# A change to a kernel

A Trainium2 kernel in raw Bass. Each change is traced through the code before it is run; then its result is given, and at the end why.

## The inputs

From the reference program:

~~~python
D_MODEL = 1024
BATCH = 1
SEQ = 128
DEPTH = 1
DEC_BATCH = 1
DEC_SEQ = 256
PAST_LEN = 128
GRID_W = 64
D_CONV = D_MODEL
D_RNN = D_MODEL
N_RNN_HEADS = 8
RNN_HEAD_DIM = D_RNN // N_RNN_HEADS
CONV_MIX_W = 3
CONV_MIX_LEFT = 1
RNN_CONV_W = 4
RNN_CONV_LEFT = 2
RG_C = 8.0
N_GROUPS = 4
EXPERTS_PER_GROUP = 8
N_EXPERTS = N_GROUPS * EXPERTS_PER_GROUP
TOP_K = 2
D_EXPERT = 512
EPS = 1e-6
D_IN = 3 * D_CONV + 2 * D_RNN + 2 * D_MODEL
IN_SPLITS = (D_CONV, 2 * D_CONV, 3 * D_CONV, 3 * D_CONV + D_RNN, 3 * D_CONV + 2 * D_RNN,
             3 * D_CONV + 2 * D_RNN + D_MODEL)
F32 = jnp.float32
kernel_name = 'hybrid_conv_rglru_hmoe_diffusion_step'
~~~

The reference program's inputs, by name, type and shape:

~~~text
x_prompt: float32 [1, 128, 1024]
x_sample: float32 [1, 256, 1024]
state_rnn: float32 [1, 1, 2, 1024]
c: float32 [1, 1024]
c_ctx: float32 [1024]
w_ada: float32 [1, 1024, 6144]
b_ada: float32 [1, 6144]
g_norm1: float32 [1, 1024]
g_norm2: float32 [1, 1024]
w_in: float32 [1, 1024, 7168]
conv_w: float32 [1, 3, 1024]
w_conv_out: float32 [1, 1024, 1024]
rnn_conv_w: float32 [1, 4, 1024]
rnn_conv_b: float32 [1, 1024]
w_gate_a: float32 [1, 2, 8, 128, 128]
b_gate_a: float32 [1, 2, 1024]
w_gate_x: float32 [1, 2, 8, 128, 128]
b_gate_x: float32 [1, 2, 1024]
lam: float32 [1, 2, 1024]
w_rnn_out: float32 [1, 1024, 1024]
w_o: float32 [1, 1024, 1024]
w_router_group: float32 [1, 1024, 4]
b_router_group: float32 [1, 4]
w_router_expert: float32 [1, 1024, 32]
b_router_expert: float32 [1, 32]
w1: float32 [1, 32, 1024, 512]
w3: float32 [1, 32, 1024, 512]
w2: float32 [1, 32, 512, 1024]
g_final: float32 [1024]
~~~

## The kernel

This version passes the check below. Parts that the changes do not touch are left out, as marked.

~~~python
from contextlib import ExitStack
import concourse.bass as bass
from concourse import mybir
F32 = mybir.dt.float32
F32R = mybir.dt.float32r
U32 = mybir.dt.uint32
I32 = mybir.dt.int32
ALU = mybir.AluOpType
ACT = mybir.ActivationFunctionType
AX_X = mybir.AxisListType.X
P = 128
EPS = 1e-6
RG_C = 8.0
GRID_W = 64
def layer_program(nc, x_prompt, x_sample, state_rnn, c, c_ctx, w_ada, b_ada, g_norm1, g_norm2, w_in,
                  conv_w, w_conv_out, rnn_conv_w, rnn_conv_b, w_gate_a, b_gate_a, w_gate_x, b_gate_x,
                  lam, w_rnn_out, w_o, w_router_group, b_router_group, w_router_expert,
                  b_router_expert, w1, w3, w2, g_final, y_prompt, y_sample, state_new):
    D = w_o.shape[1]
# ... lines 20 to 22 left out
    TT = T // P
    KD = D // P
    NG = w_router_group.shape[2]
    NE = w_router_expert.shape[2]
# ... lines 27 to 29 left out
    assert NP_TOK == P and D == 1024 and FE == 512 and NS_TOK % GRID_W == 0
    CW = 512
# ... lines 32 to 37 stand in the diff
    GAP = 3
    S0 = NP_TOK + GAP
    TG = S0 + NS_TOK
    ROWS = NS_TOK // GRID_W
    CG = 1 + NP_TOK + 1 + ROWS * (GRID_W + 1)
    CAP = 80
    OB = 4
    OC = (T - CAP) // OB
    OT = OB * OC
    assert CAP + OT == T
    BADA, CCTX, CSMP, GN1, GN2, STF, STB = 0, 48, 56, 64, 72, 80, 88
    CVW, RCW, RCB, BGA, BGX, LAM, NPAR = 96, 120, 152, 160, 176, 192, 208
    NPA = 96
    h2_dram = nc.dram_tensor("h2_rows", [T, D], F32).ap()
    y_dram = nc.dram_tensor("expert_rows", [NE * CAP, D], F32).ap()
    oy_dram = nc.dram_tensor("overflow_rows", [NE * OT, D], F32).ap()
# ... lines 54 to 99 left out
    NSPLIT = len(chunks)
# ... lines 101 to 103 left out
    C_OF = {s: n for n, s in enumerate(chunks)}
# ... lines 105 to 107 left out
    with ExitStack() as ctx:
        def sb(name, shape, dt=F32):
            return ctx.enter_context(nc.sbuf_tensor(name, shape, dt))
        def sem(name):
            return ctx.enter_context(nc.semaphore(name))
# ... lines 113 to 125 left out
        def over(name, region, shape, dt=F32, offset=0):
            return nc.alloc_sbuf_tensor_at(name, shape, dt, offset=base[region] + offset)
        ring = over("ring", "ring", [P, SLOTS, KD * CW])
        gate_w = over("gate_w", "gw", [P, KD * CW])
        cp = over("cp", "cp", [P, 2 * 4 * CG])
        h_hl = over("h_hl", "ra", [P, 2, KD, T], F32R)
        mod_sb = over("mod_sb", "ra", [P, 3, 2, D])
        moe_hl = over("moe_hl", "ra", [P, 2, XW + ZW], F32R)
        slot5 = over("slot5", "ra", [P, KD * CW], offset=MHL)
        hs_hl = over("hs_hl", "gw", [P, 2, KD, T], F32R)
        assert 4 * 2 * KD * T <= sizes["ra"] and 8 * KD * T <= sizes["gw"] + sizes["cp"]
        xcy = over("xcy", "xcy", [P, KD * TG])
        hg = over("hg", "hg", [P, KD * T])
# ... lines 139 to 144 stand in the diff
        ident = sb("ident", [P, P])
        ones = sb("ones", [P, P])
        before = sb("before", [P, P])
# ... lines 148 to 156 left out
        sp = sb("sp", [P, 6, 16])
        rate = sb("rate", [P, 2, 16])
        stc = sb("stc", [P, 16])
        stat = sb("stat", [P, 3, 3, TT])
# ... lines 161 to 169 left out
        main_w = sb("main_w", [P, TT, 2])
# ... lines 171 to 186 left out
        gw = gate_w[:, :].rearrange("p (x d h j) -> p x d h j", x=2, d=2, h=KD)
        G1, A2, B2 = mod_sb[:, 0], mod_sb[:, 1], mod_sb[:, 2]
        x_rows = hg[:, :].rearrange("p (t d) -> p t d", t=TT)
# ... lines 190 to 213 left out
        h2 = xcy[:, 0:2 * D].rearrange("p (b d) -> p b d", b=2)
        h2T = xcy[:, 2 * D:3 * D].rearrange("p (k t) -> p k t", k=KD)
        row_junk = lru[:, KD * T:KD * T + D]
        xg = xcy[:, 0:2 * D].rearrange("p (b d) -> p b d", b=2)
        y_sb = lru[:, 0:2 * D].rearrange("p (b d) -> p b d", b=2)
        sil = lru[0:CAP, 2 * D:2 * D + FE]
        z = lru[0:CAP, 2 * D + FE:2 * D + 2 * FE]
        xgT_hl = moe_hl[:, :, 0:XW]
        zT_hl = moe_hl[:, :, XW:]
        oxg = ring[:, 3, :].rearrange("p (b d) -> p b d", b=OB)
        oxgT = gate_w[:, 0:KD * OT].rearrange("p (k t) -> p k t", k=KD)
        orank = gate_w[:, 0:OT]
        oz = slot5[:, 0:JF * OT].rearrange("p (j t) -> p j t", j=JF)
        osil = slot5[:, JF * OT:JF * OT + OT]
# ... lines 228 to 236 stand in the diff
        lo_p = sem("lo_by_gpsimd")
        act_hi = sem("activation_hi")
# ... lines 239 to 248 left out
        lam_exp = sem("lam_exp")
        rate_ready = sem("rate_ready")
        ssq_ready = sem("ssq_ready")
# ... lines 252 to 259 left out
        pads_zero = sem("pads_zero")
# ... lines 261 to 277 left out
        h2_ready = sem("h2_ready")
# ... lines 279 to 283 left out
        slots_ready = sem("slots_ready")
# ... lines 285 to 302 left out
        y_out = [sem(f"y_out{s}") for s in range(2)]
        step_v = sem("vector_step")
# ... lines 305 to 310 stand in the diff
        o_landed = [sem(f"overflow_w{n}") for n in range(3)]
        o_onehot = sem("overflow_onehots")
# ... lines 313 to 327 left out
        o_added = sem("overflow_added")
        y_rows = y_dram.rearrange("(e r) d -> e r d", e=NE)
        oy_rows = oy_dram.rearrange("(e r) d -> e r d", e=NE)
        oslot_f, oslot_u, over_w = slot_f, oh_u[:, 0:TT * 2].rearrange("p (t k) -> p t k", t=TT), \
            oh[:, TT * 2:TT * 4].rearrange("p (t k) -> p t k", t=TT)
        block = ctx.enter_context(nc.Block())
        def wait_tile(eng, name):
            eng.wait_ge(tile_done, N_OF[name] + 1)
        def wait_read(eng, name):
            n = N_OF[name]
            eng.wait_ge(bank_free[n % BANKS], n // BANKS + 1)
        def quarter_of(kind, tile_):
# ... lines 340 to 349 stand in the diff
                wait_tile(eng, (kind, CT * half + q % CT))
            elif q % CT == CT - 1:
                wait_tile(eng, ("adaR", half))
            else:
                eng.wait_ge(ada_quarter, (CT - 1) * half + q % CT + 1)
        def ada_rows_of(eng, j, share):
            v, cols = j // 2 - 2, slice(j % 2 * CW, (j % 2 + 1) * CW)
            dst = (G1, B2, A2, G2)[v]
            scaled = v == 2
            for cnd in range(2):
                if share == (1 if scaled else cnd):
                    ps, free = bank[N_OF[("adaB", j, cnd)] % BANKS], bank_free[N_OF[("adaB", j, cnd)] % BANKS]
                    wait_tile(eng, ("adaB", j, cnd))
                    out = dst[:, cnd, cols]
                    if scaled:
                        eng.wait_ge(gn2_in, 32)
                        eng.scalar_tensor_tensor(out=out, in0=ps[:, :], scalar=1.0, in1=out,
                                                 op0=ALU.add, op1=ALU.mult).then_inc(free, 1)
                    elif share == 0:
                        eng.activation(out, ps[:, :], ACT.Copy).then_inc(free, 1)
# ... lines 370 to 378 left out
        def write_lo(eng, q, done):
            src, pair = quarter(q)
            eng.wait_ge(hi_ready, q + 1)
            eng.tensor_tensor(pair[:, 1], src, pair[:, 0].bitcast(F32), ALU.subtract).then_inc(done, 1)
        def wait_chunk(eng, n):
            eng.wait_ge(landed[n % SLOTS], 16 * (n // SLOTS + 1))
        def wait_chunk_used(eng, n):
            if n < NSPLIT:
# ... lines 387 to 389 left out
        def chunk_src(kind, half):
            if kind == "ada":
                return ada_v[:, :, CW * half:CW * (half + 1)]
            if kind in U_COL:
                a = U_COL[kind] + CW * half
                return win_v[:, :, a:a + CW]
            src = {"ya": wco_v, "yb": wro_v, "wo": wo_v}[kind]
# ... lines 397 to 403 stand in the diff
        assert MSUBS == 4 and 4 * NSPLIT % SUBS == 0
        def slot_of(c):
            return (c - 1) % MSLOTS
# ... lines 407 to 409 left out
        def quarters_before(i, c):
            return i * (4 * MSLOTS) + 4 * (c - 1)
        def moe_sub(j):
            return sub3[:, :, :] if j == SUBS else subs[:, j, :, :]
# ... lines 414 to 416 left out
        def _(eng):
            eng.wait_ge(x_in, 32)
            for n, (kind, half) in enumerate(chunks):
                if n == 6:
                    for x, src in enumerate((w_gate_a, w_gate_x)):
                        for d in range(2):
                            eng.dma_start(gw[:, x, d, :, :], src[0, d].rearrange("h i j -> i h j"))\
# ... lines 424 to 426 left out
                eng.dma_start(slot_k(n), chunk_src(kind, half)).then_inc(landed[n % SLOTS], 16)
            def load(i, c, src, e):
# ... lines 429 to 437 stand in the diff
                    eng.wait_ge(moe_lo, quarters_before(i, c) - 4 * MSLOTS + 4)
# ... lines 439 to 441 left out
            def load_pair(i):
                for s, (c1, c3, c2) in enumerate(pair_experts()):
# ... lines 444 to 457 left out
            with eng.If(most > CAP):
                with eng.Fori(0, NE) as e:
                    eng.wait_ge(o_end, e + 1)
                    eng.dma_start(ring[:, 0, :], w1_v[e, :, :]).then_inc(o_landed[0], 16)
# ... lines 462 to 467 stand in the diff
            eng.memset(ones[:, :], 1.0).then_inc(consts, 1)
# ... lines 469 to 477 left out
            def gather(e, s):
# ... lines 479 to 481 left out
                eng.indirect_dma_start(out=xg[0:CAP, s, :], out_offset=None, in_=h2_dram[:, :],
# ... lines 483 to 497 left out
            with eng.If(most > CAP):
                eng.wait_ge(o_list, 1)
                with eng.Fori(0, NE) as e:
# ... lines 501 to 505 left out
                    for b in range(OB):
                        eng.indirect_dma_start(
                            out=oxg[0:OC, b, :], out_offset=None, in_=h2_dram[:, :],
                            in_offset=bass.IndirectOffsetOnAxis(ap=oidx[b][:, 0:1], axis=0),
                        ).then_inc(o_xg_in, 16)
# ... lines 511 to 521 stand in the diff
            eng.wait_ge(slots_ready, TT)
# ... lines 523 to 533 stand in the diff
        def _(eng):
            def open_tile(name):
# ... lines 536 to 539 left out
            def transpose_params(j, rows):
                ps = open_tile(("par", j))
# ... lines 542 to 549 left out
            def ada_rows(j):
                ps = open_tile(("adaR", j))
                for m in range(CT):
                    q = 4 * C_OF[("ada", j)] + m
                    _, pair = quarter(q)
# ... lines 555 to 560 left out
                    mm.then_inc(tile_done if m == CT - 1 else ada_quarter, 1)
            def ada_columns(j):
                ps = open_tile(("adaC", j))
                wait_read(eng, ("adaR", j))
# ... lines 565 to 568 left out
            def ada_spread(j):
                for cnd in range(2):
                    ps = open_tile(("adaB", j, cnd))
                    if cnd == 0:
                        wait_read(eng, ("adaR", j))
# ... lines 574 to 576 left out
            def project(kind, half, x, ready=None):
                for m in range(CT):
                    ps = open_tile((kind, CT * half + m))
                    q = quarter_of(kind, CT * half + m)
                    _, pair = quarter(q)
# ... lines 582 to 630 left out
            def out_rows(t, half):
                ps = open_tile(("wo", t, half))
                n = C_OF[("wo", half)]
# ... lines 634 to 637 left out
                    mm = eng.matmul(ps[:, :], SA[:, k, t * P:(t + 1) * P], slot_k(n)[:, k, :],
                                    start=(k == 0), stop=(k == KD - 1))
# ... lines 640 to 647 stand in the diff
                mm.then_inc(tile_done, 1)
            def route(t):
# ... lines 650 to 704 left out
            def z_times(i, c, e, first):
# ... lines 706 to 710 left out
                for j in range(JF):
# ... lines 712 to 714 left out
                    for half in range(2):
                        cols = slice(half * 512, (half + 1) * 512)
# ... lines 717 to 798 left out
        def _(eng):
            steps = [0]
            def then(ins):
                ins.then_inc(step_a, 1)
                steps[0] += 1
                eng.wait_ge(step_a, steps[0])
            def tile(name):
                n = N_OF[name]
                eng.wait_ge(tile_done, n + 1)
                return bank[n % BANKS], bank_free[n % BANKS]
            fed = [0]
            def feed(last_q):
                while fed[0] <= min(last_q, 4 * NSPLIT - 1):
                    q = fed[0]
# ... lines 813 to 820 stand in the diff
                if j >= 2 * ABUF:
                    wait_tile(eng, ("adaB", j - ABUF, 1))
                eng.dma_start(arow[4:5, j % ABUF, :], b_ada[0:1, j * CW:(j + 1) * CW])\
# ... lines 824 to 830 stand in the diff
                if j < 4:
                    eng.wait_ge(xs_ready, TT)
                elif j >= 2 * ABUF:
                    wait_tile(eng, ("adaB", j - ABUF, 1))
                eng.activation(arow[0:4, j % ABUF, :], ps[0:4, :], ACT.Copy)\
                    .then_inc(free, 1)
            def feed_behind(kind, k):
                feed(quarter_of(kind, k) + SUBS)
            def rows_of(dst, src, sem_):
                eng.dma_start(dst, src).then_inc(sem_, 16)
# ... lines 841 to 857 left out
            for at, src in ((BGA, b_gate_a), (BGX, b_gate_x), (LAM, lam)):
# ... lines 859 to 865 left out
            for t in range(TT):
                if t:
                    eng.wait_ge(ssq_ready, t)
                eng.activation(junk, x_in_rows[:, t, :], ACT.Square, accum_out=stat[:, 0, 0, t:t + 1])\
                    .then_inc(ssq_ready, 1)
            eng.wait_ge(mean_ready, 1)
# ... lines 872 to 888 stand in the diff
                eng.wait_ge(h_whole, k + 1)
                eng.activation(h_hl[:, 0, k, :], xTr[:, k, :], ACT.Copy).then_inc(act_hi, 1)
            eng.wait_ge(pads_zero, 2)
            def copy_xr(h):
                ps, free = tile(("xr", h))
                if h >= 2:
                    eng.wait_ge(xc_ready, h - 1)
                eng.activation(xrp[:, h % 2, 2:2 + NP_TOK], ps[:, 0:NP_TOK], ACT.Copy)
                eng.activation(xrp[:, h % 2, 2 + S0:2 + TG], ps[:, NP_TOK:T], ACT.Copy)\
                    .then_inc(free, 1)
                feed_behind("xr", h)
            def gate_sigmoids(b):
                if b >= 1:
                    eng.wait_ge(batch_done, b)
                for h in (2 * b, 2 * b + 1):
                    for d in range(2):
                        for x, (dst, bias) in enumerate(((r_b, BGA), (i_b, BGX))):
                            ps, free = tile(("gate", h, d, x))
                            col = bias + d * KD + h
                            eng.activation(dst[:, d, h % 2, :], ps[:, 0:TG], ACT.Sigmoid,
                                           bias=pT[:, col:col + 1]).then_inc(free, 1)
            def gate_exps(b):
# ... lines 911 to 915 left out
                if b == 0:
                    eng.wait_ge(rate_ready, 1)
                for h in (2 * b, 2 * b + 1):
                    for d in range(2):
                        col = d * KD + h
                        eng.activation(a_b[:, d, h % 2, :], r_b[:, d, h % 2, :], ACT.Exp,
                                       scale=rate[:, 0, col:col + 1]).then_inc(exp_done, 1)
                for h in (2 * b, 2 * b + 1):
                    for d in range(2):
                        col = d * KD + h
                        eng.activation(r_b[:, d, h % 2, :], r_b[:, d, h % 2, :], ACT.Tanh,
                                       scale=rate[:, 1, col:col + 1]).then_inc(exp_done, 1)
# ... lines 928 to 930 left out
            def copy_c(half):
                for m in range(CT):
# ... lines 933 to 935 left out
                    eng.activation(cpad[:, m, 1:1 + NP_TOK], ps[:, 0:NP_TOK], ACT.Copy)
                    eng.activation(cpad[:, m, 2 + NP_TOK:].rearrange("p (r q) -> p r q", r=ROWS)[:, :, 0:GRID_W],
                                   ps[:, NP_TOK:T].rearrange("p (r q) -> p r q", r=ROWS), ACT.Copy)\
                        .then_inc(free, 1)
                    feed_behind("c", CT * half + m)
            def gelus(half):
                for m in range(CT):
                    k = CT * half + m
# ... lines 944 to 949 left out
                    feed_behind("g", k)
# ... lines 951 to 958 stand in the diff
            copy_xr(5)
            gate_roots(0)
            copy_xr(6)
            copy_xr(7)
# ... lines 963 to 983 left out
            for kind, dst in (("ma", SA), ("mb", SB)):
                for k in range(KD):
                    ps, free = tile((kind, k))
                    eng.activation(dst[:, k, :], ps[:, 0:T], ACT.Sigmoid).then_inc(free, 1)
                    feed_behind(kind, k)
                    if kind == "mb":
                        eng.wait_ge(hg_ready, KD)
                        eng.activation(hs_hl[:, 0, k, :], hs[:, k, :], ACT.Copy).then_inc(act_hi, 1)
# ... lines 992 to 994 left out
            for k in range(KD):
                feed_behind("yb", k)
                if k == 2:
                    for kk in range(KD):
                        wait_read(eng, ("b", kk))
                        eng.activation(h_hl[:, 0, kk, :], ya_in[:, kk, :], ACT.Copy).then_inc(act_hi, 1)
            follow("ya", 0)
            follow("ya", 1)
            for cnd in range(2):
                eng.dma_start(A2[:, cnd, :], g_norm2[0].partition_broadcast(P)).then_inc(gn2_in, 16)
# ... lines 1005 to 1014 left out
            eng.activation(st_sb, ps[0:16, 0:P], ACT.Copy).then_inc(free, 1)
# ... lines 1016 to 1018 left out
            def route_copies(t):
                for half in range(2):
# ... lines 1021 to 1023 left out
                    eng.activation(h2T[:, 4 * half:4 * half + 4, :].rearrange("p k t -> p (k t)"),
                                   ps[:, :], ACT.Copy).then_inc(free, 1)
            def norm_rows(t):
                eng.wait_ge(x1_ready, t + 1)
                eng.activation(row_junk, x_rows[:, t, :], ACT.Square, accum_out=stat[:, 1, 0, t:t + 1])\
                    .then_inc(ssq_ready, 1)
# ... lines 1030 to 1036 stand in the diff
                eng.activation(rt[:, t, 0:NG], lg[:, t, 0:NG], ACT.Exp, bias=rt[:, t, 32:33],
                               accum_out=rt[:, t, 33:34])
                eng.activation(rt[:, t, 34:35], rt[:, t, 35:36], ACT.Exp).then_inc(texp_ready, 1)
# ... lines 1040 to 1058 stand in the diff
                                   ACT.Copy).then_inc(moe_hi, 1)
            def rows_hi(e):
                eng.wait_ge(xg_used, e + 1)
                for b in range(2):
                    ins = eng.activation(xgT_hl[:, 0, b * 4 * CAP:(b + 1) * 4 * CAP], bank[b][:, 0:4 * CAP],
                                         ACT.Copy)
                ins.then_inc(xgT_a, 1)
            def z_hi(e):
                eng.wait_ge(zT_done, e + 1)
                eng.activation(zT_hl[:, 0, 0:JF * CAP], bank[6][:, 0:JF * CAP], ACT.Copy).then_inc(zT_a, 1)
            def y_store(e, s, used, stores):
# ... lines 1070 to 1072 left out
                eng.activation(y_sb[0:CAP, s, 0:512], bank[4][0:CAP, :], ACT.Copy).then_inc(y_a, 1)
# ... lines 1074 to 1112 left out
            with eng.If(most > CAP):
                with eng.Fori(0, NE) as e:
                    for b in range(OB):
                        eng.wait_ge(o_trans, e * OB + b + 1)
                        eng.activation(oxgT[:, 0:4, b * OC:(b + 1) * OC],
                                       bank[0][:, 0:4 * OC].rearrange("p (k t) -> p k t", k=4),
                                       ACT.Copy).then_inc(o_xgT, 1)
# ... lines 1120 to 1123 left out
                    for b in range(OB):
                        eng.wait_ge(o_down, e * OB + b + 1)
                        eng.activation(oy[0:OC, 0:512], bank[4][0:OC, :], ACT.Copy).then_inc(o_y, 1)
                        eng.wait_ge(o_y, e * (2 * OB) + 2 * b + 3)
                        eng.dma_start(oy_rows[e, b * OC:(b + 1) * OC, :], oy[0:OC, :]).then_inc(o_yout, 16)
# ... lines 1129 to 1145 stand in the diff
            steps = [0]
            def then(ins):
                ins.then_inc(step_v, 1)
                steps[0] += 1
                eng.wait_ge(step_v, steps[0])
            def tile(name):
                n = N_OF[name]
                eng.wait_ge(tile_done, n + 1)
# ... lines 1154 to 1159 stand in the diff
            eng.wait_ge(ssq_ready, TT)
            mean_square(0, slice(0, TT))
            eng.wait_ge(rms_ready, 1)
            then(eng.reciprocal(stat[:, 0, 0, :], stat[:, 0, 2, :]))
# ... lines 1164 to 1195 stand in the diff
            eng.tensor_scalar(selv[:, :], selc[:, :], ident[0:5, 4:5], None, ALU.add).then_inc(selectors, 1)
            eng.wait_ge(selectors, 2)
            for cnd in range(2):
                eng.tensor_scalar(selb[:, cnd, :], ones[0:5, :], selv[:, cnd:cnd + 1], None, ALU.mult)\
                    .then_inc(selectors, 1)
            def ada_lo(j, ms):
                for m in ms:
                    write_lo(eng, 4 * C_OF[("ada", j)] + m, lo_v)
            def ada_columns(j):
                ps, free = tile(("adaC", j))
                bias = pT[:, BADA + CT * j:BADA + CT * (j + 1)]
                for cnd in range(2):
                    last = eng.tensor_tensor(
                        mod[:, CT * j:CT * (j + 1), cnd],
                        ps[:, 0:2 * CT].rearrange("p (m c) -> p m c", c=2)[:, :, cnd], bias, ALU.add)
                last.then_inc(free, 1)
# ... lines 1212 to 1220 left out
            for cnd in range(2):
                last = eng.scalar_tensor_tensor(out=A1[:, :, cnd], in0=mod[:, KD:2 * KD, cnd], scalar=1.0,
# ... lines 1223 to 1228 left out
            for k in range(KD + 1):
                if k < KD:
                    wait_read(eng, ("xT", k))
                    for cnd, (a, b) in enumerate(((0, NP_TOK), (NP_TOK, T))):
                        last = eng.tensor_scalar(xTr[:, k, a:b], xTr[:, k, a:b], A1[:, k, cnd:cnd + 1],
                                                 mod[:, k, cnd:cnd + 1], ALU.mult, ALU.add)
                    last.then_inc(h_whole, 1)
# ... lines 1236 to 1238 left out
            def conv_rnn(h):
                wait_read(eng, ("xr", h))
                src = xrp[:, h % 2, :]
                then(eng.tensor_scalar(xc[:, h, :], src[:, 0:TG], pT[:, RCW + h:RCW + h + 1],
                                       pT[:, RCB + h:RCB + h + 1], ALU.mult, ALU.add))
                for tap in range(1, 4):
                    col = RCW + tap * KD + h
                    ins = eng.scalar_tensor_tensor(out=xc[:, h, :], in0=src[:, tap:tap + TG],
                                                   scalar=pT[:, col:col + 1], in1=xc[:, h, :],
                                                   op0=ALU.mult, op1=ALU.add)
# ... lines 1249 to 1254 stand in the diff
                        n = N_OF[("gate", h, d, 1)]
                        eng.wait_ge(bank_free[n % BANKS], n // BANKS + 1)
# ... lines 1257 to 1261 left out
                eng.scalar_tensor_tensor(out=r_f, in0=q_f, scalar=1.0, in1=r_f, op0=ALU.add,
                                         op1=ALU.mult).then_inc(q_ready, 1)
            def scans(b):
# ... lines 1265 to 1269 left out
                for hh in range(2):
# ... lines 1271 to 1273 left out
                    last = eng.tensor_tensor_scan(r_b[:, 1, hh, ::-1], a_b[:, 1, hh, ::-1],
# ... lines 1275 to 1282 left out
            def conv_grid(half):
                for m in range(CT):
# ... lines 1285 to 1296 left out
                    dst = ycv[:, m, 0:CG - 2]
                    then(eng.tensor_scalar(dst, src[:, 0:CG - 2], pT[:, CVW + k:CVW + k + 1], None, ALU.mult))
                    for tap in range(1, 3):
                        col = CVW + tap * KD + k
                        ins = eng.scalar_tensor_tensor(out=dst, in0=src[:, tap:tap + CG - 2],
# ... lines 1302 to 1319 left out
            def times_gelu(half):
                for m in range(CT):
                    k = CT * half + m
                    n = N_OF[("g", k)]
                    eng.wait_ge(bank_free[n % BANKS], n // BANKS + 1)
# ... lines 1325 to 1332 stand in the diff
            for h in range(5, KD):
                conv_rnn(h)
# ... lines 1335 to 1350 left out
                ps, free = tile(("yb", k))
# ... lines 1352 to 1356 left out
            for k in range(KD):
# ... lines 1358 to 1361 left out
                wait_read(eng, ("yb", k))
                eng.tensor_tensor(SA[:, k, :], SA[:, k, :], SB[:, k, :], ALU.add).then_inc(merged_ready, 1)
# ... lines 1364 to 1370 left out
            def residual(t):
                cnd = 0 if t == 0 else 1
                for half in range(2):
                    cols = slice(half * CW, (half + 1) * CW)
                    ps, free = tile(("wo", t, half))
                    eng.tensor_tensor(wo_tmp, ps[:, :], G1[:, cnd, cols], ALU.mult).then_inc(free, 1)
                    eng.wait_ge(free, N_OF[("wo", t, half)] // BANKS + 1)
                    ins = eng.tensor_tensor(x_rows[:, t, cols], x_rows[:, t, cols], wo_tmp, ALU.add)
# ... lines 1379 to 1381 left out
                eng.wait_ge(ssq_ready, TT + t + 1)
                mean_square(1, slice(t, t + 1))
            def norm2(t):
                cnd = 0 if t == 0 else 1
                eng.wait_ge(rms_ready, t + 2)
                then(eng.reciprocal(stat[:, 1, 0, t:t + 1], stat[:, 1, 2, t:t + 1]))
# ... lines 1388 to 1398 stand in the diff
                eng.wait_ge(bias_in, 32)
                eng.tensor_tensor(lg[:, t, 0:NG], ps[:, 0:NG], br[:, 0:NG], ALU.add)
                eng.tensor_tensor(le[:, t, :], ps[:, NG:NG + NE], br[:, NG:], ALU.add).then_inc(free, 1)
# ... lines 1402 to 1407 left out
                for g in range(1, NG):
                    then(eng.scalar_tensor_tensor(out=r[:, 16:24], in0=le[:, t, g * EG:(g + 1) * EG],
                                                  scalar=r[:, 40 + g:41 + g], in1=r[:, 16:24],
                                                  op0=ALU.mult, op1=ALU.add))
# ... lines 1412 to 1419 left out
                for k in range(2):
                    last = eng.tensor_scalar(pick[:, t, k, :], iota[:, 0:NE], r[:, 46 + k:47 + k], None,
# ... lines 1422 to 1425 left out
                for k in range(2):
                    last = eng.tensor_scalar(tok_oh[:, t, k, :], pick[:, t, k, :], tok[:, t:t + 1], None,
# ... lines 1428 to 1435 left out
            def place(t):
                ps, free = tile(("rank", t))
                for k in range(2):
                    ins = eng.tensor_tensor(rank_m[:, k, :], ps[:, 0:NE], pick[:, t, k, :], ALU.mult)
# ... lines 1440 to 1442 left out
                for k in range(2):
                    last = eng.tensor_scalar(rank_oh[:, t, k, :], iota[:, 0:CAP], rank[:, t, k:k + 1],
                                             None, ALU.is_equal)
                last.then_inc(onehots_ready, 1)
            def slots(t):
# ... lines 1448 to 1452 left out
                eng.tensor_copy(slot_u[:, t, :], slot_f[:, t, :]).then_inc(slots_ready, 1)
            for j in range(4, 12):
                for cnd in range(2):
                    wait_read(eng, ("adaB", j, cnd))
# ... lines 1457 to 1485 left out
            def rows_lo(e):
                eng.wait_ge(xgT_a, e + 1)
                for b in range(2):
                    cols = slice(b * 4 * CAP, (b + 1) * 4 * CAP)
                    ins = eng.tensor_tensor(xgT_hl[:, 1, cols], bank[b][:, 0:4 * CAP],
# ... lines 1491 to 1496 left out
            def y_half(s, used, stores):
# ... lines 1498 to 1500 left out
                eng.tensor_copy(y_sb[0:CAP, s, 512:D], bank[5][0:CAP, :]).then_inc(y_v, 1)
# ... lines 1502 to 1532 left out
            for s, cs in enumerate(pair_experts()):
                expert(1, s, cs)
            with eng.Fori(2, PAIRS - 1) as i:
                for s, cs in enumerate(pair_experts()):
                    expert(i, s, cs)
            for s, cs in enumerate(pair_experts()):
                expert(PAIRS - 1, s, cs, last=(s == 1))
            lo(PAIRS, 0, range(SUBS))
            z_lo(NE - 1)
            y_half(0, quarters_before(PAIRS, 0), (PAIRS - 1) * 16)
            lo(PAIRS, 0, range(SUBS, 4))
# ... lines 1544 to 1551 stand in the diff
                eng.tensor_tensor(x_rows[:, t, :], x_rows[:, t, :], y0, ALU.add).then_inc(done, 1)
            eng.wait_ge(flag_ready, 1)
            most = eng.value_load(flag[0:1, 0:1], min_val=0, max_val=T)
            with eng.If(most > CAP):
# ... lines 1556 to 1573 left out
                with eng.Fori(0, NE) as e:
# ... lines 1575 to 1583 left out
                    for b in range(OB):
                        eng.wait_ge(o_y, e * (2 * OB) + 2 * b + 2)
                        eng.tensor_copy(oy[0:OC, 512:D], bank[5][0:OC, :]).then_inc(o_y, 1)
                o_steps = [0]
                def then_o(ins):
                    ins.then_inc(step_o, 1)
                    o_steps[0] += 1
                    eng.wait_ge(step_o, o_steps[0])
                for t in range(TT):
                    then_o(eng.tensor_scalar(oslot_f[:, t, :], rank[:, t, :], float(CAP), 0.0,
                                           ALU.subtract, ALU.max))
                    then_o(eng.scalar_tensor_tensor(out=oslot_f[:, t, :], in0=rt[:, t, 46:48],
                                                  scalar=float(OT), in1=oslot_f[:, t, :],
                                                  op0=ALU.mult, op1=ALU.add))
                    then_o(eng.scalar_tensor_tensor(out=over_w[:, t, :], in0=rank[:, t, :],
                                                  scalar=float(CAP), in1=wts[:, t, :],
                                                  op0=ALU.is_ge, op1=ALU.mult))
# ... lines 1601 to 1619 stand in the diff
        'b_router_expert', 'w1', 'w3', 'w2', 'g_final']
def kernel(**inputs):
# ... lines 1622 to 1638 left out
~~~

## The check

Each version is built for the chip and then run in the instruction-level simulator with its race detector on. The run must end, and the outputs must be finite and agree with the reference within bounds. A version can fail by a data race, a semaphore race, a deadlock, NaN or inf, wrong values, a read of memory that it has not written, or a refusal by the build. The simulator fills memory that was never written with NaN and refuses most reads of bytes that still belong to an earlier tile.

## Change 1, to the kernel above

~~~diff
--- before.py
+++ after.py
@@ -32,6 +32,7 @@
     CT = CW // P
     SLOTS = 4
     MSLOTS = 6
+    ASUBS = 5
     SUBS = 3
     QUART = KD * CW // 4
     BANKS = 6
@@ -139,6 +140,7 @@
         lru = over("lru", "lru", [P, 4 * 4 * TG])
         xrp = over("xrp", "xrp", [P, 2, TG + 3])
         subs = over("subs", "sub", [P, SUBS, 2, QUART], F32R)
+        subs_more = over("subs_more", "gw", [P, ASUBS - SUBS, 2, QUART], F32R)
         sub3 = over("sub3", "lru", [P, 2, QUART], F32R, offset=4 * (2 * D + 2 * FE))
         oh = sb("oh", [P, 2 * TT * 2 * NE + TT * NE + TT * 2 * CAP])
         pT = sb("pT", [P, NPAR])
@@ -228,9 +230,9 @@
         oy = slot5[:, 2048:2048 + D]
         olist_f = slot5[0:OC, 2048 + D:2048 + D + OB * NE].bitcast(U32)
         olist = olist_f.rearrange("p (b e) -> p b e", b=OB)
-        yg = ring[:, 0, :].rearrange("p (b k d) -> p b k d", b=2, k=2)
-        o_rows = ring[:, 1, 0:2 * D].rearrange("p (b d) -> p b d", b=2)
-        o_junk = ring[:, 1, 2 * D:3 * D]
+        yg = ring[:, 0:TT, :].rearrange("p b (k d) -> p b k d", k=KD * CW // D)
+        o_rows = ring[:, 3, 0:TT * D].rearrange("p (b d) -> p b d", b=TT)
+        o_junk = ring[:, 3, TT * D:(TT + 1) * D]
         landed = [sem(f"chunk_landed{s}") for s in range(MSLOTS)]
         hi_ready = sem("hi_ready")
         lo_v = sem("lo_by_vector")
@@ -305,6 +307,7 @@
         step_a = sem("scalar_step")
         step_o = sem("overflow_vector_step")
         yg_in = [sem(f"yg_in{s}") for s in range(TT)]
+        y0_scaled = sem("y0_scaled")
         res_ready = sem("residual_ready")
         out_ready = sem("out_ready")
         out_sent = [sem(f"out_sent{t}") for t in range(TT)]
@@ -340,10 +343,20 @@
             return 4 * C_OF[(kind, tile_ // CT)] + tile_ % CT
         def quarter(q):
             n, m = q // CT, q % CT
-            pair = subs[:, q % SUBS, :, :]
+            pair = subs[:, sub_of(q)] if sub_of(q) < SUBS else subs_more[:, sub_of(q) - SUBS]
             if chunks[n][0] == "ada":
                 return slot_k(n)[:, 2 * m:2 * m + 2, :], pair.rearrange("p x (k n) -> p x k n", k=2)
             return slot_k(n)[:, :, m * P:(m + 1) * P], pair.rearrange("p x (k n) -> p x k n", k=KD)
+        def sub_of(q):
+            first = quarter_of("ada", 4 * CT)
+            r = (q - first) % ASUBS
+            return q % SUBS if q < first else ((first + r) % SUBS if r < SUBS else r)
+        def wait_sub_free(eng, q):
+            users = [u for u in range(q) if sub_of(u) == sub_of(q)]
+            if users:
+                wait_quarter_used(eng, users[-1])
+            elif sub_of(q) >= SUBS:
+                wait_tile(eng, ("yb", KD - 1))
         def wait_quarter_used(eng, q):
             kind, half = chunks[q // CT]
             if kind != "ada":
@@ -397,7 +410,6 @@
             return src[:, :, CW * half:CW * (half + 1)]
         def slot_k(n):
             return ring[:, n % SLOTS, :].rearrange("p (k n) -> p k n", k=KD)
-        MSLOTS = 6
         moe_slots = [ring[:, 0, :], ring[:, 1, :], gate_w[:, :], ring[:, 2, :], ring[:, 3, :], slot5[:, :]]
         moe_landed = [landed[0], landed[1], landed[4], landed[2], landed[3], landed[5]]
         MSUBS = SUBS + 1
@@ -429,9 +441,9 @@
                 slot = moe_slots[slot_of(c)]
                 if isinstance(i, int) and quarters_before(i, c) < 4 * MSLOTS:
                     if slot_of(c) == 2:
-                        wait_tile(eng, ("yb", KD - 1))
+                        wait_tile(eng, ("adaR", 11))
                     elif slot_of(c) == 5:
-                        eng.wait_ge(h2_ready, TT)
+                        eng.wait_ge(h2_ready, 2 * TT)
                     else:
                         wait_chunk_used(eng, N1 - SLOTS + (0, 1, None, 2, 3)[slot_of(c)])
                 else:
@@ -462,6 +474,12 @@
                     eng.dma_start(ring[:, 1, :], w3_v[e, :, :]).then_inc(o_landed[1], 16)
                     eng.dma_start(ring[:, 2, :].rearrange("p (j n) -> p j n", j=JF),
                                   w2_v[e, :, :, :]).then_inc(o_landed[2], 16)
+            for t in range(TT):
+                eng.wait_ge(out_ready, t + 1)
+                dst = y_prompt[0] if t == 0 else y_sample[0, (t - 1) * P:t * P, :]
+                eng.dma_start(dst, o_rows[:, t, :]).then_inc(out_sent[t], 16)
+            for t in range(TT):
+                eng.wait_ge(out_sent[t], 16)
         @block.gpsimd
         def _(eng):
             eng.memset(ident[:, :], 0.0).then_inc(consts, 1)
@@ -511,11 +529,9 @@
                 eng.wait_ge(o_yout, 16 * NE * OB)
                 eng.wait_ge(o_slots, 1)
                 for t in range(TT):
-                    if t >= 2:
-                        eng.wait_ge(o_added, t - 1)
                     for k in range(2):
                         eng.indirect_dma_start(
-                            out=yg[:, t % 2, k, :], out_offset=None, in_=oy_dram[:, :],
+                            out=yg[:, t, k, :], out_offset=None, in_=oy_dram[:, :],
                             in_offset=bass.IndirectOffsetOnAxis(ap=oslot_u[:, t, k:k + 1], axis=0),
                         ).then_inc(o_yg_in[t], 16)
                 eng.wait_ge(o_added, TT)
@@ -523,11 +539,9 @@
             for s in range(2):
                 eng.wait_ge(y_out[s], 16 * PAIRS)
             for t in range(TT):
-                if t >= 2:
-                    eng.wait_ge(res_ready, t - 1)
                 for k in range(2):
                     eng.indirect_dma_start(
-                        out=yg[:, t % 2, k, :], out_offset=None, in_=y_dram[:, :],
+                        out=yg[:, t, k, :], out_offset=None, in_=y_dram[:, :],
                         in_offset=bass.IndirectOffsetOnAxis(ap=slot_u[:, t, k:k + 1], axis=0),
                     ).then_inc(yg_in[t], 16)
         @block.tensor
@@ -640,8 +654,7 @@
                 mm.then_inc(tile_done, 1)
             def transpose_h2(t, half):
                 ps = open_tile(("h2T", t, half))
-                if half == 0:
-                    eng.wait_ge(h2_ready, t + 1)
+                eng.wait_ge(h2_ready, 2 * t + half + 1)
                 for m in range(4):
                     k = 4 * half + m
                     mm = eng.transpose(ps[:, m * P:(m + 1) * P], h2[:, t % 2, k * P:(k + 1) * P], ident[:, :])
@@ -813,8 +826,7 @@
                     src, pair = quarter(q)
                     if q % 4 == 0:
                         wait_chunk(eng, q // 4)
-                    if q >= SUBS:
-                        wait_quarter_used(eng, q - SUBS)
+                    wait_sub_free(eng, q)
                     eng.activation(pair[:, 0], src, ACT.Copy).then_inc(hi_ready, 1)
                     fed[0] += 1
             def bias_row(j):
@@ -824,7 +836,7 @@
                     .then_inc(arow_bias_in[j % ABUF], 16)
             def ada_copies(j):
                 for m in range(CT):
-                    feed(4 * C_OF[("ada", j)] + m + SUBS)
+                    feed(4 * C_OF[("ada", j)] + m + (SUBS if j < 4 else ASUBS))
                     if m == 0 and 6 <= j + 2 < 12:
                         bias_row(j + 2)
                 ps, free = tile(("adaR", j))
@@ -872,17 +884,14 @@
             eng.activation(stat[:, 0, 2, :], stat[:, 0, 1, :], ACT.Sqrt).then_inc(rms_ready, 1)
             wait_read(eng, ("par", 0))
             wait_read(eng, ("par", 1))
-            then(eng.activation(sp[:, 0, :], pT[:, LAM:NPAR], ACT.Abs))
-            eng.activation(sp[:, 1, :], sp[:, 0, :], ACT.Exp, scale=-1.0).then_inc(lam_exp, 1)
             eng.activation(cvec[:, :, :], pT[:, CCTX:CCTX + 2 * KD].rearrange("p (c k) -> p k c", c=2),
                            ACT.Silu).then_inc(cvec_ready, 1)
             eng.wait_ge(cvec_ready, 1)
             eng.activation(cst[:, :, 0:2], cvec[:, :, :], ACT.Copy).then_inc(cvec_ready, 1)
+            feed(SUBS - 1)
             for k in range(KD):
                 ps, free = tile(("xT", k))
                 eng.activation(xTr[:, k, :], ps[:, 0:T], ACT.Copy).then_inc(free, 1)
-                if k == 3:
-                    feed(2)
             for j in range(4):
                 ada_copies(j)
             for k in range(KD):
@@ -951,8 +960,12 @@
             def follow(kind, half):
                 for m in range(CT):
                     feed_behind(kind, CT * half + m)
-            for h in range(4):
-                copy_xr(h)
+            copy_xr(0)
+            copy_xr(1)
+            then(eng.activation(sp[:, 0, :], pT[:, LAM:NPAR], ACT.Abs))
+            eng.activation(sp[:, 1, :], sp[:, 0, :], ACT.Exp, scale=-1.0).then_inc(lam_exp, 1)
+            copy_xr(2)
+            copy_xr(3)
             gate_sigmoids(0)
             gate_exps(0)
             copy_xr(4)
@@ -1030,7 +1043,7 @@
                 eng.wait_ge(mean_ready, t + 2)
                 eng.activation(stat[:, 1, 2, t:t + 1], stat[:, 1, 1, t:t + 1], ACT.Sqrt)\
                     .then_inc(rms_ready, 1)
-                eng.wait_ge(h2_ready, t + 1)
+                eng.wait_ge(h2_ready, 2 * t + 2)
                 eng.dma_start(h2_dram[t * P:(t + 1) * P, :], h2[:, t % 2, :]).then_inc(h2_out[t], 16)
             def top_exps(t):
                 eng.wait_ge(tops_ready, t + 1)
@@ -1040,19 +1053,19 @@
             norm_rows(0)
             route_copies(0)
             norm_rows(1)
-            top_exps(0)
             route_copies(1)
             norm_rows(2)
-            top_exps(1)
             route_copies(2)
-            top_exps(2)
+            for t in range(TT):
+                top_exps(t)
             def hi(i, c, js=range(4)):
                 for j in js:
                     q = quarters_before(i, c) + j
                     if j == 0:
                         eng.wait_ge(moe_landed[slot_of(c)], moe_count(i, c))
                     if isinstance(i, int) and q < SUBS:
-                        wait_quarter_used(eng, 4 * NSPLIT - SUBS + q)
+                        last = max(u for u in range(4 * NSPLIT) if sub_of(u) == q)
+                        wait_quarter_used(eng, last)
                     elif not isinstance(i, int) or q > SUBS:
                         eng.wait_ge(moe_used, q - MSUBS + 1)
                     eng.activation(moe_sub(j)[:, 0, :], moe_slots[slot_of(c)][:, j * QUART:(j + 1) * QUART],
@@ -1129,17 +1142,19 @@
                         eng.wait_ge(o_yout, e * (16 * OB) + 16 * b + 16)
                     eng.sem_inc(o_end, 1)
             for t in range(TT):
+                eng.wait_ge(yg_in[t], 32)
+                eng.wait_ge(slots_ready, t + 1)
+                eng.activation(yg[:, t, 0, :], yg[:, t, 0, :], ACT.Copy, scale=main_w[:, t, 0:1])\
+                    .then_inc(y0_scaled, 1)
+            for t in range(TT):
                 eng.wait_ge(res_ready, t + 1)
+                if t:
+                    eng.wait_ge(ssq_ready, 2 * TT + t)
                 eng.activation(o_junk, x_rows[:, t, :], ACT.Square, accum_out=stat[:, 2, 0, t:t + 1])\
                     .then_inc(ssq_ready, 1)
                 eng.wait_ge(mean_ready, TT + t + 2)
                 eng.activation(stat[:, 2, 2, t:t + 1], stat[:, 2, 1, t:t + 1], ACT.Sqrt)\
                     .then_inc(rms_ready, 1)
-                eng.wait_ge(out_ready, t + 1)
-                dst = y_prompt[0] if t == 0 else y_sample[0, (t - 1) * P:t * P, :]
-                eng.dma_start(dst, o_rows[:, t % 2, :]).then_inc(out_sent[t], 16)
-            for t in range(TT):
-                eng.wait_ge(out_sent[t], 16)
             eng.wait_ge(state_out, 16)
         @block.vector
         def _(eng):
@@ -1154,6 +1169,11 @@
                 return bank[n % BANKS], bank_free[n % BANKS]
             eng.memset(cpad, 0.0).then_inc(pads_zero, 1)
             eng.memset(lg[:, :, :], -3.0e38)
+            for j, (a, b) in enumerate(((0, NPA), (NPA, NPAR))):
+                ps, free = tile(("par", j))
+                eng.tensor_copy(pT[:, a:b], ps[:, 0:b - a]).then_inc(free, 1)
+                wait_read(eng, ("par", j))
+            eng.memset(xrp[:, :, :], 0.0).then_inc(pads_zero, 1)
             def mean_square(norm, sl):
                 eng.tensor_scalar(stat[:, norm, 1, sl], stat[:, norm, 0, sl], 1.0 / D, EPS,
                                   ALU.mult, ALU.add).then_inc(mean_ready, 1)
@@ -1164,32 +1184,11 @@
             for t in range(TT):
                 eng.tensor_scalar(xs[:, t, :], x_in_rows[:, t, :], stat[:, 0, 0, t:t + 1], None, ALU.mult)\
                     .then_inc(xs_ready, 1)
-            for j, (a, b) in enumerate(((0, NPA), (NPA, NPAR))):
-                ps, free = tile(("par", j))
-                eng.tensor_copy(pT[:, a:b], ps[:, 0:b - a]).then_inc(free, 1)
-                wait_read(eng, ("par", j))
-            eng.memset(xrp[:, :, :], 0.0).then_inc(pads_zero, 1)
             eng.wait_ge(cvec_ready, 2)
             eng.wait_ge(consts, 2)
             eng.tensor_scalar(cst_all[:, 4 * KD:], ones[:, :], 0.0, None, ALU.mult)
             eng.tensor_tensor(cst[:, :, 2:4], cvec[:, :, :], cst[:, :, 0:2].bitcast(F32), ALU.subtract)\
                 .then_inc(cvec_ready, 1)
-            eng.wait_ge(lam_exp, 1)
-            then(eng.tensor_scalar(sp[:, 2, :], sp[:, 1, :], 2.0, None, ALU.add))
-            then(eng.reciprocal(sp[:, 3, :], sp[:, 2, :]))
-            then(eng.tensor_tensor(sp[:, 2, :], sp[:, 1, :], sp[:, 3, :], ALU.mult))
-            then(eng.tensor_tensor(sp[:, 3, :], sp[:, 2, :], sp[:, 2, :], ALU.mult))
-            then(eng.tensor_scalar(sp[:, 4, :], sp[:, 3, :], 1.0 / 17, None, ALU.mult))
-            for odd in (15, 13, 11, 9, 7, 5, 3):
-                then(eng.scalar_tensor_tensor(out=sp[:, 4, :], in0=sp[:, 4, :], scalar=1.0 / odd,
-                                              in1=sp[:, 3, :], op0=ALU.add, op1=ALU.mult))
-            then(eng.scalar_tensor_tensor(out=sp[:, 4, :], in0=sp[:, 4, :], scalar=1.0,
-                                          in1=sp[:, 2, :], op0=ALU.add, op1=ALU.mult))
-            then(eng.tensor_scalar(sp[:, 5, :], pT[:, LAM:NPAR], -1.0, 0.0, ALU.mult, ALU.max))
-            then(eng.scalar_tensor_tensor(out=sp[:, 5, :], in0=sp[:, 4, :], scalar=2.0,
-                                          in1=sp[:, 5, :], op0=ALU.mult, op1=ALU.add))
-            eng.tensor_scalar(rate[:, 0, :], sp[:, 5, :], -RG_C, None, ALU.mult)
-            eng.tensor_scalar(rate[:, 1, :], sp[:, 5, :], RG_C, None, ALU.mult).then_inc(rate_ready, 1)
             eng.wait_ge(consts, 6)
             eng.tensor_tensor(selc[:, :], ident[0:5, 0:2], ident[0:5, 2:4], ALU.add).then_inc(selectors, 1)
             eng.wait_ge(selectors, 1)
@@ -1249,6 +1248,23 @@
                     if tap < 3:
                         then(ins)
                 ins.then_inc(xc_ready, 1)
+            def decay_rates():
+                eng.wait_ge(lam_exp, 1)
+                then(eng.tensor_scalar(sp[:, 2, :], sp[:, 1, :], 2.0, None, ALU.add))
+                then(eng.reciprocal(sp[:, 3, :], sp[:, 2, :]))
+                then(eng.tensor_tensor(sp[:, 2, :], sp[:, 1, :], sp[:, 3, :], ALU.mult))
+                then(eng.tensor_tensor(sp[:, 3, :], sp[:, 2, :], sp[:, 2, :], ALU.mult))
+                then(eng.tensor_scalar(sp[:, 4, :], sp[:, 3, :], 1.0 / 17, None, ALU.mult))
+                for odd in (15, 13, 11, 9, 7, 5, 3):
+                    then(eng.scalar_tensor_tensor(out=sp[:, 4, :], in0=sp[:, 4, :], scalar=1.0 / odd,
+                                                  in1=sp[:, 3, :], op0=ALU.add, op1=ALU.mult))
+                then(eng.scalar_tensor_tensor(out=sp[:, 4, :], in0=sp[:, 4, :], scalar=1.0,
+                                              in1=sp[:, 2, :], op0=ALU.add, op1=ALU.mult))
+                then(eng.tensor_scalar(sp[:, 5, :], pT[:, LAM:NPAR], -1.0, 0.0, ALU.mult, ALU.max))
+                then(eng.scalar_tensor_tensor(out=sp[:, 5, :], in0=sp[:, 4, :], scalar=2.0,
+                                              in1=sp[:, 5, :], op0=ALU.mult, op1=ALU.add))
+                eng.tensor_scalar(rate[:, 0, :], sp[:, 5, :], -RG_C, None, ALU.mult)
+                eng.tensor_scalar(rate[:, 1, :], sp[:, 5, :], RG_C, None, ALU.mult).then_inc(rate_ready, 1)
             def gate_inputs(b):
                 for h in (2 * b, 2 * b + 1):
                     for d in range(2):
@@ -1325,8 +1341,11 @@
                     eng.wait_ge(batch_done, k // 2 + 1)
                     eng.tensor_tensor(hs[:, k, :], hs[:, k, :], gtmp[:, k % 2, :], ALU.mult)\
                         .then_inc(hg_ready, 1)
-            for h in range(4):
-                conv_rnn(h)
+            conv_rnn(0)
+            conv_rnn(1)
+            decay_rates()
+            conv_rnn(2)
+            conv_rnn(3)
             gate_inputs(0)
             conv_rnn(4)
             scans(0)
@@ -1388,11 +1407,15 @@
                 if t >= 2:
                     eng.wait_ge(h2_out[t - 2], 16)
                     eng.wait_ge(tile_done, N_OF[("h2T", t - 2, 1)] + 1)
-                then(eng.scalar_tensor_tensor(out=h2[:, t % 2, :], in0=x_rows[:, t, :],
-                                              scalar=stat[:, 1, 0, t:t + 1], in1=A2[:, cnd, :],
-                                              op0=ALU.mult, op1=ALU.mult))
-                eng.tensor_tensor(h2[:, t % 2, :], h2[:, t % 2, :], B2[:, cnd, :], ALU.add)\
-                    .then_inc(h2_ready, 1)
+                halves = [slice(a, a + CW) for a in range(0, D, CW)]
+                for cols in halves:
+                    last = eng.scalar_tensor_tensor(out=h2[:, t % 2, cols], in0=x_rows[:, t, cols],
+                                                    scalar=stat[:, 1, 0, t:t + 1], in1=A2[:, cnd, cols],
+                                                    op0=ALU.mult, op1=ALU.mult)
+                then(last)
+                for cols in halves:
+                    eng.tensor_tensor(h2[:, t % 2, cols], h2[:, t % 2, cols], B2[:, cnd, cols], ALU.add)\
+                        .then_inc(h2_ready, 1)
             def choose(t):
                 r, u = rt[:, t, :], rti[:, t, :]
                 ps, free = tile(("route", t))
@@ -1544,8 +1567,7 @@
             y_half(1, quarters_before(PAIRS, 0) + 4, (PAIRS - 1) * 16)
             eng.wait_ge(gfin_in, 16)
             def add_experts(t, w, done, then):
-                y0, y1 = yg[:, t % 2, 0, :], yg[:, t % 2, 1, :]
-                then(eng.tensor_scalar(y0, y0, w[:, t, 0:1], None, ALU.mult))
+                y0, y1 = yg[:, t, 0, :], yg[:, t, 1, :]
                 then(eng.scalar_tensor_tensor(out=y0, in0=y1, scalar=w[:, t, 1:2], in1=y0,
                                               op0=ALU.mult, op1=ALU.add))
                 then(eng.tensor_tensor(y0, y0, G2[:, 0 if t == 0 else 1, :], ALU.mult))
@@ -1601,19 +1623,30 @@
                 eng.tensor_copy(oslot_u, oslot_f[:, :, :]).then_inc(o_slots, 1)
                 for t in range(TT):
                     eng.wait_ge(o_yg_in[t], 32)
+                    then_o(eng.tensor_scalar(yg[:, t, 0, :], yg[:, t, 0, :], over_w[:, t, 0:1], None, ALU.mult))
                     add_experts(t, over_w, o_added, then_o)
-            for t in range(TT):
+            def combine(t):
                 eng.wait_ge(yg_in[t], 32)
+                eng.wait_ge(y0_scaled, t + 1)
                 add_experts(t, main_w, res_ready, then)
+            def last_mean(t):
                 eng.wait_ge(ssq_ready, 2 * TT + t + 1)
                 mean_square(2, slice(t, t + 1))
+            def last_norm(t):
                 eng.wait_ge(rms_ready, TT + t + 2)
                 then(eng.reciprocal(stat[:, 2, 0, t:t + 1], stat[:, 2, 2, t:t + 1]))
-                if t >= 2:
-                    eng.wait_ge(out_sent[t - 2], 16)
-                eng.scalar_tensor_tensor(out=o_rows[:, t % 2, :], in0=x_rows[:, t, :],
+                eng.scalar_tensor_tensor(out=o_rows[:, t, :], in0=x_rows[:, t, :],
                                          scalar=stat[:, 2, 0, t:t + 1], in1=gfin,
                                          op0=ALU.mult, op1=ALU.mult).then_inc(out_ready, 1)
+            combine(0)
+            combine(1)
+            last_mean(0)
+            combine(2)
+            last_mean(1)
+            last_norm(0)
+            last_mean(2)
+            last_norm(1)
+            last_norm(2)
 _INS = ['x_prompt', 'x_sample', 'state_rnn', 'c', 'c_ctx', 'w_ada', 'b_ada', 'g_norm1', 'g_norm2', 'w_in',
         'conv_w', 'w_conv_out', 'rnn_conv_w', 'rnn_conv_b', 'w_gate_a', 'b_gate_a', 'w_gate_x',
         'b_gate_x', 'lam', 'w_rnn_out', 'w_o', 'w_router_group', 'b_router_group', 'w_router_expert',
~~~

### Trace

1. Diff in order.
 - `ASUBS = 5`, with `subs_more` over region "gw".
 - `yg`, `o_rows` and `o_junk` re-laid over ring slots 0 to 2 and 3; new semaphore `y0_scaled`.
 - `quarter`, `sub_of`, `wait_sub_free`: operand buffers for split quarters. The second `MSLOTS = 6` is dropped.
 - Loads: slot 2 waits on `adaR 11`, slot 5 on `h2_ready` 2·TT.
 - Output stores move from scalar to sync; gathers lose their `t >= 2` waits.
 - `h2_ready` counts halves: transpose, row store and norm2.
 - Scalar: earlier `feed(SUBS - 1)`, softplus start moved after `copy_xr(1)`, `top_exps` moved last, y0 scaling added, `ssq_ready` self-wait.
 - Vector: parameter copies and `xrp` memset first, `decay_rates` after `conv_rnn(1)`, split norm2, pipelined ending.

2. Sizes. T = 128 + 256 = 384, so TT = 3, and TG = 128 + 3 + 256 = 387. KD·CW = 4096, so `k=KD * CW // D` is 4 and `yg` is [128, 3, 4, 1024], with k = 0, 1 used. `o_rows` takes columns 0 to 3071 of slot 3 and `o_junk` 3072 to 4095. QUART = 1024, so `subs_more` is 2·2·1024·4 = 16384 bytes per partition, exactly the span of `gate_w`. Everything fits, and removing the second `MSLOTS` changes nothing because the first stands above.

3. `sub_of`. Let F = first quarter of ada 4. Below F it is q % 3, as before. At F, F+1, F+2 it gives (F+r)%3, whose previous user is q-3. F+3 and F+4 give 3 and 4, with no user: `wait_tile(eng, ("yb", KD - 1))`. F+5 returns to F's buffer and the list's last user is F. F+8 waits for F+3, the last quarter of ada 4, through `adaR`. Every trip names the true previous user.

4. Do the bytes of "gw" hold something live at F+3? `hs_hl` spans 2·8·384·4 = 24576 bytes over gw and cp and feeds the yb products. Matmuls complete in program order on TensorE (the Trainium skill, TensorE page), so the yb 7 tile count covers all its reads. The scalar hi write follows that wait, and the lo write follows `hi_ready`. The next owner is the MoE slot 2 load, now behind `adaR 11`. The printed feeding order is yb, ya, then ada 4 onward, with `out_rows` reading `slot_k` unsplit, so no later split quarter should use buffers 3 or 4. The chunk list itself is left out.

5. Can deeper feeding deadlock? In `ada_copies(j)`, m = 0 feeds base+5, whose buffer needs base+0 used; m = 3 feeds base+8, needing base+3. The old distance 3 needed the same quarters. The extra demand is chunk C+2 landed, whose ring slot needs chunk C-2 used, already past. The PE progress required is unchanged.

6. MoE entry: `last = max(u for u in range(4 * NSPLIT) if sub_of(u) == q)` is the real final user of buffers 0, 1 and 2. `ada_quarter` counts three per ada chunk, so (CT-1)·half + m + 1 remains right.

7. Start of scalar. `feed(SUBS - 1)` waits on chunk 0, which sync loads after `x_in`; neither depends on the xT copies. Might `subs` overlay `x_in_rows`, still read by vector? The views of early buffers are left out. `subs` sits at offset 0 of its own region "sub", and no printed alias shares it.

8. Start of vector. It now waits for the par tiles before `xs`. Would PE need `xs` first? Scalar already waits for both par reads before freeing any xT bank. With 8 xT tiles and 6 banks, par must come before the xT tiles run out of banks, and `transpose_params` is defined first. Scalar issues its parameter loads before its Square loop. The exact PE call order is left out; par first is the natural reading. `xrp` has its own region, and `pads_zero` still reaches 2.

9. Softplus. Scalar after `copy_xr(1)`: Abs, `then`, Exp, `lam_exp`. Vector: `conv_rnn(1)` needs the xr 1 copy, then `lam_exp`. Between that copy and Abs stands only `feed_behind("xr", 1)`, which needs quarters already used and a loaded chunk. `copy_xr(2)` wants `xc_ready` 1, given by `conv_rnn(0)`. `rate_ready` is incremented before `conv_rnn(2)`, and `gate_exps(0)` waits for it. No cycle.

10. `h2_ready`: two per t, ending at 6. Transpose (t, half) waits 2t+half+1: 1, 2, 3 and so on to 6. The row store waits 2t+2. Slot 5 waits 6, after the last B2 read. In norm2 `then(last)` covers both products on the strict FIFO, and the additions follow. For t = 2 the old `h2_out[0]` and `h2T` waits remain before the first write. All printed uses agree.

11. `top_exps` last. Scalar now reaches `norm_rows(2)` without giving any `texp_ready`. Should vector wait for `texp_ready` before `residual(2)` or `norm2(2)`, it would hang: `x1_ready` 3 or `h2_ready` 6 would never come. The vector's call sequence and its wait on `texp_ready` are left out, so this stays open; printed `norm2`, `place` and the visible part of `choose` show no such wait.

12. Ending, gathers. Writing ring slots 0 to 2 follows `y_out` at 16·PAIRS on both parities; full DMA counts mean the stores landed, hence all expert products and their weight reads. In the overflow branch, `o_yout` protects the first gathers, and `o_added` TT precedes the main ones. Each t has its own slot, so dropped `t >= 2` waits guarded nothing still shared.

13. y0 scaling. Scalar waits `yg_in[t]` 32, then `slots_ready` t+1. The `main_w` write is left out, but its computation belongs before the slot copy on the same FIFO if it sits in `slots`. Operands are SBUF and the scale is a [128,1] pointer, which ACTIVATE takes. Vector waits `y0_scaled` t+1 before reading. The overflow path retains its own multiplication with `over_w` before `add_experts`; no weight is lost or doubled.

14. Final counts. `ssq_ready` stands at 6, `mean_ready` at 4, `rms_ready` at 4. Vector: combine 0, combine 1, wait ssq 7. Scalar t = 0: `res_ready` 1, Square gives 7, waits mean 5; vector gives 5; Sqrt gives rms 5. Scalar t = 1: `res_ready` 2 and ssq 7 hold, giving 8. Vector: combine 2, ssq 8, mean 6, `last_norm(0)` at rms 5. t = 2 gives ssq 9, mean 7, rms 7. `eng.wait_ge(ssq_ready, 2 * TT + t)` orders the shared `o_junk`. It all closes.

15. Stores: sync waits `out_ready` t+1 and then reads `o_rows[:, t]`, never rewritten. Slot 3's earlier readers are ordered through `y_out`, `yg_in` and `res_ready`.

16. No printed line fails. The riskiest new access is `subs_more` over `hs_hl`, closed by `wait_tile(eng, ("yb", KD - 1))` and, at the far end, `wait_tile(eng, ("adaR", 11))`. The chief remaining doubt is the moved `top_exps` against the unseen vector order, which would be a deadlock. The forecast is a pass.

Verdict before the run: it passes the check (chance of passing: 77 in 100).

### Result

The version passed the check.

## Why change 1 passed

A near version deadlocked:

~~~text
DeadlockException: Deadlock detected!
simulate(): machine quiescent with 13 timeline(s) still parked — deadlock:
  Core 0: ACT waits for DVE, DVE waits for ACT.
  The program has branches, so an instruction said to be still to come may never run.
  Core 0: ACT is stuck at I-5488 (DMACopy, kernel.py:1152): out_ready (Sem196) is 0 and must be >= 1. DVE I-7000 (TensorScalarPtr, kernel.py:1635) would add 1, but comes 2 instructions after I-6996, where DVE is stuck; 2 more instructions would add to it.
  Core 0: DVE is stuck at I-6996 (TensorScalarPtr, kernel.py:1175): ssq_ready (Sem128) is 7 and must be >= 8. ACT I-5490 (Activation, kernel.py
~~~

From that version to this one:

~~~diff
--- before.py
+++ after.py
@@ -475,4 +475,10 @@
                     eng.dma_start(ring[:, 2, :].rearrange("p (j n) -> p j n", j=JF),
                                   w2_v[e, :, :, :]).then_inc(o_landed[2], 16)
+            for t in range(TT):
+                eng.wait_ge(out_ready, t + 1)
+                dst = y_prompt[0] if t == 0 else y_sample[0, (t - 1) * P:t * P, :]
+                eng.dma_start(dst, o_rows[:, t, :]).then_inc(out_sent[t], 16)
+            for t in range(TT):
+                eng.wait_ge(out_sent[t], 16)
         @block.gpsimd
         def _(eng):
@@ -1143,4 +1149,6 @@
             for t in range(TT):
                 eng.wait_ge(res_ready, t + 1)
+                if t:
+                    eng.wait_ge(ssq_ready, 2 * TT + t)
                 eng.activation(o_junk, x_rows[:, t, :], ACT.Square, accum_out=stat[:, 2, 0, t:t + 1])\
                     .then_inc(ssq_ready, 1)
@@ -1148,9 +1156,4 @@
                 eng.activation(stat[:, 2, 2, t:t + 1], stat[:, 2, 1, t:t + 1], ACT.Sqrt)\
                     .then_inc(rms_ready, 1)
-                eng.wait_ge(out_ready, t + 1)
-                dst = y_prompt[0] if t == 0 else y_sample[0, (t - 1) * P:t * P, :]
-                eng.dma_start(dst, o_rows[:, t, :]).then_inc(out_sent[t], 16)
-            for t in range(TT):
-                eng.wait_ge(out_sent[t], 16)
             eng.wait_ge(state_out, 16)
         @block.vector
~~~

The fragile place is the ending, where vector now runs ahead: `combine(0)`, `combine(1)`, `last_mean(0)`, `combine(2)`, `last_mean(1)`, and only then `last_norm(0)`, the first increment of `out_ready`. `last_mean(1)` waits for `ssq_ready` 2·3+1+1 = 8, so scalar must issue the Square of t = 1 before any output row exists.

The near version kept `eng.wait_ge(out_ready, t + 1)` and the store inside scalar's loop. The message shows the cycle: ACT at the DMACopy with `out_ready` 0 and needing 1, DVE at I-6996 with `ssq_ready` 7 and needing 8. The increment from DVE I-7000 comes after I-6996, and the missing Square comes after ACT's blocked store.

In this version the wait and `eng.dma_start(dst, o_rows[:, t, :])` stand at the end of sync's program, where neither ACT nor DVE waits behind them. Scalar gives 7, 8, 9 on `ssq_ready`, against vector's waits for 7, 8, 9. Before change 1, scalar had the same wait, but vector finished row t before starting t+1, so it was met.

The rule comes from the code and the message: an engine's program issues in order, so a blocked wait also withholds every increment behind it.

On a chip. No chip run of this version is shown, and a pass in the simulator leaves that open.

The trace in hindsight. The forecast was right. Step 14 decided it: starting from `ssq_ready` 6, `mean_ready` 4 and `rms_ready` 4, it ran the three rows and reached 9, 7 and 7, which the code confirms. Step 15 placed the stores on sync, though it did not say that this move is what frees scalar. Step 16 named `subs_more` as the riskiest access; its waits hold, but the near run failed elsewhere. Steps 4, 7, 8, 11 and 13 rested partly on left-out lines: chunk order, early buffer views, PE call order, vector's wait on `texp_ready`, and the `main_w` write. The pass settles in the simulator that none of these blocks or corrupts this run.

To carry over. When one engine's loop is software-pipelined across rows, rerun every partner engine's loop with semaphore values, and look for a wait on a late result (here `out_ready`, the output row that the store reads) standing ahead of an increment that the pipelined engine now needs earlier.
